# A change to a kernel

A Trainium2 kernel in raw Bass. Each change is traced through the code before it is run; then its result is given, and at the end why.

## The inputs

From the reference program:

~~~python
D_MODEL = 1024
BATCH = 1
SEQ = 1024
DEPTH = 1
N_HEADS = 8
HEAD_DIM = 64
N_KV_HEADS = 2
GROUP = N_HEADS // N_KV_HEADS
ATTN_WIDTH = N_HEADS * HEAD_DIM
KV_WIDTH = 2 * N_KV_HEADS * HEAD_DIM
N_NSA_BRANCHES = 3
CMP_BLOCK = 32
CMP_STRIDE = 16
CMP_HIDDEN = 64
SEL_BLOCK = 64
SEL_TOP_N = 16
WINDOW = 512
Q_BLOCK = 128
POOL_GROUPS = 4
POOL_GROUP_DIM = 128
POOL_WIDTH = POOL_GROUPS * POOL_GROUP_DIM
POOL_WINDOWS = (2, 4, 8, 16)
N_MIXERS = 2
D_FF = 4 * D_MODEL
IN_WIDTH = ATTN_WIDTH + N_NSA_BRANCHES * KV_WIDTH + N_NSA_BRANCHES * N_HEADS + POOL_WIDTH + N_MIXERS * D_MODEL
EPS = 1e-6
NEG = -1e30
FORCE = 1e6
kernel_name = "nsa_pool_gated_hybrid"
_drawn_inputs = setup_inputs
def setup_inputs(seed: int = 0) -> dict:
    key = jax.random.key(seed)
    ks = jax.random.split(key, 16)
    def nrm(k, shape, fan_in):
        return jax.random.normal(k, shape, jnp.float32) * (fan_in ** -0.5)
    def gain(k, shape):
        return 1.0 + 0.02 * jax.random.normal(k, shape, jnp.float32)
    return {
        "x": jax.random.normal(ks[0], (BATCH, SEQ, D_MODEL), jnp.float32),
        "norm1_g": gain(ks[1], (DEPTH, D_MODEL)),
        "w_in": nrm(ks[2], (DEPTH, D_MODEL, IN_WIDTH), D_MODEL),
        "cmp_pe": 0.02 * jax.random.normal(ks[3], (DEPTH, 2, CMP_BLOCK, HEAD_DIM), jnp.float32),
        "cmp_w1": nrm(ks[4], (DEPTH, 2, CMP_BLOCK, HEAD_DIM, CMP_HIDDEN), CMP_BLOCK * HEAD_DIM),
        "cmp_w2": nrm(ks[5], (DEPTH, 2, CMP_HIDDEN, HEAD_DIM), CMP_HIDDEN),
        "w_attn_proj": nrm(ks[6], (DEPTH, ATTN_WIDTH, D_MODEL), ATTN_WIDTH),
        "w_pool": nrm(ks[7], (DEPTH, POOL_GROUPS, POOL_GROUP_DIM, POOL_GROUP_DIM), POOL_GROUP_DIM),
        "pool_scale": gain(ks[8], (DEPTH, POOL_WIDTH)),
        "w_pool_proj": nrm(ks[9], (DEPTH, POOL_WIDTH, D_MODEL), POOL_WIDTH),
        "w_out": nrm(ks[10], (DEPTH, D_MODEL, D_MODEL), D_MODEL),
        "norm2_g": gain(ks[11], (DEPTH, D_MODEL)),
        "w_ff1": nrm(ks[12], (DEPTH, D_MODEL, D_FF), D_MODEL),
        "w_ff2": nrm(ks[13], (DEPTH, D_FF, D_MODEL), D_FF),
        "final_g": gain(ks[14], (D_MODEL,)),
    }
def setup_inputs(seed=0):
    import zlib
    import numpy as np
    out = dict(_drawn_inputs(seed))
    spreads = {}
    factors = {'norm1_g': 4.742,
     'cmp_pe': 200.0,
     'pool_scale': 18.338,
     'norm2_g': 13.312,
     'final_g': 23.653}
    for name, (base, spread) in spreads.items():
        noise = np.random.default_rng([zlib.crc32(name.encode()), seed]).standard_normal(out[name].shape)
        drawn = base * np.exp(spread * noise) if base else spread * noise
        out[name] = __import__('jax').numpy.asarray(drawn.astype(out[name].dtype))
    for name, factor in factors.items():
        out[name] = (out[name] * factor).astype(out[name].dtype)
    return out
~~~

## The kernel

This version passes the check below. Parts that the changes do not touch are left out, as marked.

~~~python
import concourse.bass as bass
from concourse import mybir
from contextlib import ExitStack
def hybrid_trunk(nc, x, norm1_g, w_in, cmp_pe, cmp_w1, cmp_w2, w_attn_proj, w_pool, pool_scale,
                 w_pool_proj, w_out, norm2_g, w_ff1, w_ff2, final_g, out):
    f32 = mybir.dt.float32
    f32r = mybir.dt.float32r
    ALU = mybir.AluOpType
    ACT = mybir.ActivationFunctionType
    P = 128
    S, D = x.shape[1], x.shape[2]
    KT = D // P
# ... lines 13 to 36 left out
    PAIRS = FF // (2 * P)
    RP = 2
    ROUNDS = PAIRS // RP
    I_B11, I_B21, I_T2, I_T1, I_T3, I_B22, I_T4, N_PROD = 0, 1, 2, 3, 4, 5, 6, 7
# ... lines 41 to 57 left out
    with ctx:
# ... lines 59 to 205 left out
        for part in range(2):
            for j in range(HK):
                for name in ("A11", "A12", "A22", "S1", "S2", "S3", "S4"):
                    if j < HK - 1 or name in ("A11", "S3"):
                        home = free_tiles.pop(0)
                    elif name in ("A12", "S1", "S2"):
# ... lines 212 to 215 left out
                    if part and name in ("S1", "S2", "S3", "S4"):
# ... lines 217 to 224 left out
        for q in range(RP):
            for c, name in enumerate(("A11", "A12", "A22", "S1", "S2", "S3", "S4")):
                for part in range(2):
                    hid[name, q, part] = at(f"h{name}_{q}_{part}", [P, HALF], hid_homes[q][2 * c + part], f32r)
                if name in ("S1", "S2", "S3", "S4"):
# ... lines 230 to 235 left out
        RING = 4
        ring_hi = [at(f"ring_hi{c}", [P, HK, P], WHI + TILE * ((2 + c) % RING), f32r) for c in range(RING)]
        ring_lo = [at(f"ring_lo{c}", [P, HK, P], WLO + TILE * ((2 + c) % RING), f32r) for c in range(RING)]
        b11, b12, b21, b22 = (raw[c][:] for c in range(4))
        source = {I_B11: b11, I_B21: b21, I_T2: t2[:], I_T1: b11, I_T3: b12, I_B22: b22, I_T4: t2[:]}
# ... lines 241 to 342 left out
        def last_done(c):
            return 2 * N5 + DONE_ROUND * (ROUNDS - 1) + RP * N_PROD + c + 1
# ... lines 345 to 352 left out
        N_LAST = item(ROUNDS - 1, RP * N_PROD)
# ... lines 354 to 357 left out
        def weights_of(g):
            if g >= N_LAST + RING:
                return last_hi[:, g - N_LAST - RING], last_lo[:, g - N_LAST - RING]
            return ring_hi[g % RING][:], ring_lo[g % RING][:]
# ... lines 362 to 365 left out
        HID_AT = {I_T2: 0, I_T3: 1, I_B22: 2, I_T4: 3}
        HID_NAME = ("A11", "A22", "A12", "S1")
        HID_LO = ("A11", "A22", "A12", "S2", "S1", "S3", "S4")
# ... lines 369 to 374 left out
        HI_ORDER = [(name, j) for j in range(HK) for name in ("A11", "S3")] + \
                   [(name, j) for j in range(HK) for name in ("A12", "A22", "S1", "S2", "S4")]
        LO_ORDER = [(name, j) for j in range(HK) for name in ("A11", "S3")] + \
                   [(name, j) for j in range(HK) for name in ("A12", "S2", "S1", "S4", "A22")]
        RAW_ORDER = [("S3", j) for j in range(HK)] + [(name, j) for j in range(HK) for name in ("S1", "S2", "S4")]
        PRODUCTS = (("A11", "X"), ("A12", "Z"), ("S2", "X"), ("S1", "Y"), ("S3", "X"), ("S4", "Y"), ("A22", "X"))
# ... lines 381 to 399 left out
        def _(sp):
# ... lines 401 to 420 left out
            def load_unit(n):
                if n < N1:
                    load(n, w_in_u[:, :, bass.ds(proj_col(n), P)], n % 2)
                elif n < N3:
# ... lines 425 to 578 left out
            def load_down(m, split):
                sp.wait_ge(w_lo, split)
                sp.dma_start(raw_dn[m % 4][:], w_ff2_u[:, HK * (ROUNDS - 1):HK * ROUNDS, m * P:(m + 1) * P]).then_inc(dn_in[m % 4], 16)
            N_SETS = SETS * (ROUNDS - 1) + RP
# ... lines 583 to 587 left out
            for n in range(1, N_SETS):
# ... lines 589 to 595 left out
                sp.wait_ge(w_lo, past + I_B22 + 1)
                load_set(n, 3)
            for m in range(KT):
                load_down(m, N5 + N_LAST - N_PROD + (I_T3, I_T3, I_T4, I_T4)[m] + 1 if m < 4 else N5 + N_LAST + m - 4 + 1)
# ... lines 600 to 605 left out
            for b in range(4):
                for e in range(2):
                    sp.wait_ge(added[b][e], 16 * QUADS * (ROUNDS - 1))
# ... lines 609 to 620 left out
        def _(pool):
# ... lines 622 to 685 left out
            for r in range(ROUNDS - 1):
# ... lines 687 to 697 left out
        def _(act):
# ... lines 699 to 891 left out
            def item_hi(g):
                n, i = divmod(g, N_PROD)
                if g < N_LAST:
                    if i in (I_B11, I_B21):
                        act.wait_ge(up_in[2 * i], 16 * (n + 1))
                    if i == I_B22:
                        act.wait_ge(up_in[3], 16 * (n + 1))
                    if i in (I_T1, I_T2, I_T3, I_T4):
                        act.wait_ge(t_ready, 4 * n + {I_T1: 1, I_T2: 2, I_T3: 3, I_T4: 4}[i])
# ... lines 901 to 905 left out
                elif g < RING:
                    act.wait_ge(u_done, 2 * N5)
                elif g < N_LAST + RING:
                    act.wait_ge(u_done, item_done(g - RING))
# ... lines 910 to 912 left out
            def op_high(name, j):
                dst = ops[name, j, 0][:]
                if name in ("S1", "S2", "S4"):
                    act.wait_ge(op_raw, RAW_ORDER.index((name, j)) + 1)
                    nc.scalar.activation(dst, raws[name, j][:], ACT.Copy).then_inc(op_hi, 1)
                elif name == "S3":
                    act.wait_ge(op_raw, RAW_ORDER.index((name, j)) + 1)
                    nc.scalar.activation(dst, raws[name, j][:], ACT.Copy, scale=g2[:, j:j + 1]).then_inc(op_hi, 1)
                else:
                    m, h = {"A11": (j, 0), "A12": (j + HK, 0), "A22": (j + HK, 1)}[name]
                    act.wait_ge(res[h], m + 1)
                    nc.scalar.activation(dst, xT[:, m, h * HALF:(h + 1) * HALF], ACT.Copy, scale=g2[:, m:m + 1]).then_inc(op_hi, 1)
            def pre_product(j):
                nc.scalar.activation(raws["S1", j][:], xT[:, j, HALF:], ACT.Copy, scale=g2[:, j:j + 1]).then_inc(pre_ready, 1)
            COPY_AT = {0: (0, "X"), I_T2: (1, "X"), I_T1: (2, "Y"), I_T4: (3, "X")}
            def copy_up(p, i):
                r, q = divmod(p, RP)
                b, which = COPY_AT[i]
                act.wait_ge(u_done, up_done(p, i))
                if r:
                    act.wait_ge(added[b][q], 16 * QUADS * r)
                nc.scalar.activation(sums[b][q][:], up_bank(p, which), ACT.Copy).then_inc(copied, 1)
            def square_x(m, h):
                act.wait_ge(sq_sum, 2 * m + h)
                nc.scalar.activation(sqt[:], xT[:, m, h * HALF:(h + 1) * HALF], ACT.Square).then_inc(sq_ready, 1)
            for m in range(KT):
                n = N4 + m
                if m < KT - 1:
                    split_hi(n + 1, (n + 1) % 2, raw_need(n + 1))
                else:
                    item_hi(0)
                    item_hi(1)
                j = m % HK
                if m < HK:
                    op_high("A11", j)
                    act.wait_ge(res[1], m + 1)
                    if j < HK - 1:
                        pre_product(j)
                    op_high("S3", j)
                else:
                    op_high("A12", j)
                    if j == HK - 1:
                        pre_product(j)
                    square_x(m, 0)
                    op_high("A22", j)
                    if j == HK - 1:
                        item_hi(2)
                    for name in ("S1", "S2"):
                        op_high(name, j)
                    if j == HK - 1:
                        item_hi(3)
                        copy_up(0, 0)
                    op_high("S4", j)
                    square_x(m, 1)
            def copy_down(r, d, i, e):
                b, which = COPY_AT[i]
                act.wait_ge(u_done, down_done(r, d, i, e))
                if d:
                    act.wait_ge(added[b][e], 16 * (QUADS * r + d))
                else:
                    act.wait_ge(hid_sum, 4 * (RP * r + e + 1))
                    act.wait_ge(hid_lo, hid_counts(RP * r + e)[0] + 3)
                nc.scalar.activation(sums[b][e][:], down_bank(r, d, which, e), ACT.Copy).then_inc(copied, 1)
            def hidden_hi(p, c):
                t = sums[SUM_TILE[c]][p % RP][:]
                act.wait_ge(relued, 4 * p + c + 1)
                nc.scalar.activation(t, t, ACT.Square).then_inc(squared, 1)
                if c < 3 or p >= PAIRS - RP:
                    if p == 1 and c == 0:
                        act.wait_ge(st_res, 16 * HALVES)
                    act.wait_ge(squared, 4 * p + c + 1)
                    nc.scalar.activation(hid[HID_NAME[c], p % RP, 0][:], t, ACT.Copy).then_inc(hid_hi, 1)
            def hidden_sums_hi(p, names):
                for name in names:
                    act.wait_ge(hid_sum, 4 * p + ("S1", "S2", "S4", "S3").index(name) + 1)
                    nc.scalar.activation(hid[name, p % RP, 0][:], hid_raw[name, p % RP][:], ACT.Copy).then_inc(hid_hi, 1)
            def root2_of():
                for h in range(2):
                    act.wait_ge(ms_done, 2)
                    nc.scalar.activation(inv2[:, h * HALF:(h + 1) * HALF], psU[:, 2 + h], ACT.Sqrt, scale=1.0 / D, bias=epsb[:]).then_inc(root2, 1)
            for r in range(ROUNDS):
                for k in range(SETS if r < ROUNDS - 1 else RP):
                    p, d = RP * r + k, k - RP
                    for i in range(N_PROD):
                        g = item(r, N_PROD * k + i)
                        tail = i == 0 and 1 <= k <= RP and r < ROUNDS - 1
# ... lines 999 to 1010 stand in the diff
                        if p == 0 and i == I_T2:
# ... lines 1012 to 1018 stand in the diff
                cols = slice(h * HALF, (h + 1) * HALF)
                act.wait_ge(res[h], KT + m + 1)
                if m and (i - 2) % KT and i >= 2:
                    act.wait_ge(fin_add, (i - 2) - (i - 2) // KT)
                nc.scalar.activation(sqf[:, i % 2] if m else sqs[:, h], xF[:, m, cols], ACT.Square).then_inc(fin_sq, 1)
                act.wait_ge(fin_sq, i + 1)
                if i < HALVES - 1:
                    nc.scalar.activation(xF[:, m, cols], xF[:, m, cols], ACT.Copy, scale=gf[:, m:m + 1]).then_inc(fin_x, 1)
            def root_f(h):
                act.wait_ge(fin_ss, h + 1)
                nc.scalar.activation(msq[:, 4 * h:4 * h + 4], sum_bank(h), ACT.Sqrt, scale=1.0 / D, bias=epsb[:]).then_inc(fin_rms, 1)
            def result(t):
                act.wait_ge(fin_r, t // 4 + 1)
                act.wait_ge(fin_t, TURNS.index(t) + 1)
                if t >= 4:
                    act.wait_ge(st_out[t % 4], 32)
                for c in range(2):
                    nc.scalar.activation(ost[:, t % 4, c * HALF:(c + 1) * HALF], fin_half(t, c), ACT.Copy,
                                         scale=msq[:, t:t + 1]).then_inc(fin_o[1], 1)
            for m in range(RING, KT):
                item_hi(N_LAST + m)
            for i in range(HALVES):
                square_f(i)
                if i == KT + 1:
                    root_f(0)
                if i in (KT + 3, KT + 5):
                    result(i - KT - 2)
            root_f(1)
            for t in (5, 7):
                result(t)
        @block.vector
        def _(dve):
            count = [0]
            def link(ins):
                count[0] += 1
                ins.then_inc(chain_v, 1)
                dve.wait_ge(chain_v, count[0])
            def split_lo(n, slot):
                dve.wait_ge(w_hi, n + 1)
                nc.vector.tensor_tensor(wlo[:, slot], wraw[:, slot], whi[:, slot].bitcast(f32), ALU.subtract).then_inc(w_lo, 1)
            def split_lo_gate(n, slot):
                dve.wait_ge(w_hi, n + 1)
                nc.vector.tensor_tensor(whi[:, slot, :, 32:32 + NG], wraw[:, slot, :, 0:NG], whi[:, slot, :, 0:NG].bitcast(f32),
                                        ALU.subtract).then_inc(w_lo, 1)
            def normalize(t):
                dve.wait_ge(rms_ready, t + 1)
                nc.vector.reciprocal(msq[:, t:t + 1], msq[:, t:t + 1]).then_inc(rstd_ready, 1)
                dve.wait_ge(rstd_ready, t + 1)
                xs = xt[:, t, :].rearrange("p (h n) -> p h n", h=2)
                nc.vector.scalar_tensor_tensor(out=xs, in0=xs, scalar=msq[:, t:t + 1], in1=g1b,
                                               op0=ALU.mult, op1=ALU.mult).then_inc(xs_ready, 1)
            def h_low(t):
                for q in range(2):
                    dve.wait_ge(h_hi, 2 * t + q + 1)
                    last = nc.vector.tensor_tensor(alo[:, 4 * q:4 * q + 4, t * P:(t + 1) * P],
                                                   turn_bank(t, q).rearrange("p (k t) -> p k t", k=4),
                                                   ahi[:, 4 * q:4 * q + 4, t * P:(t + 1) * P].bitcast(f32), ALU.subtract)
                last.then_inc(h_lo, 1)
            dve.wait_ge(consts, 2)
            dve.wait_ge(g1_ps, 1)
            for t in range(3):
                normalize(t)
            h_low(0)
            normalize(3)
            h_low(1)
            h_low(2)
            split_lo(0, 0)
            h_low(3)
            normalize(4)
            normalize(5)
            split_lo(1, 1)
            h_low(4)
            normalize(6)
            h_low(5)
            normalize(7)
            h_low(6)
            dve.wait_ge(gain_t, 1)
            nc.vector.tensor_copy(gcol[:], psU[:, 3, 0:GAINS]).then_inc(gain_ready, 1)
            h_low(7)
            def evac_proj(n, slot, col, reuse=None):
# ... lines 1099 to 1165 left out
            for n in range(N1):
                if n + 1 == U_GATE:
                    split_lo_gate(n + 1, (n + 1) % 2)
                elif n:
# ... lines 1170 to 1351 left out
            def combine(g):
                n, i = divmod(g, N_PROD)
                if g >= N_LAST or i > I_T1:
                    return
                if i == 0:
                    dve.wait_ge(up_in[1], 16 * (n + 1))
                    nc.vector.tensor_tensor(b11, b12, b11, ALU.subtract).then_inc(t_ready, 1)
                elif i == 1:
                    dve.wait_ge(t_ready, 4 * n + 1)
                    dve.wait_ge(up_in[3], 16 * (n + 1))
                    nc.vector.tensor_tensor(t2[:], b11, b22, ALU.subtract).then_inc(t_ready, 1)
                elif i == 2:
                    nc.vector.tensor_tensor(b12, b22, b12, ALU.subtract).then_inc(t_ready, 1)
                else:
                    dve.wait_ge(t_ready, 4 * n + 2)
                    nc.vector.tensor_tensor(t2[:], b21, t2[:], ALU.add).then_inc(t_ready, 1)
            def op_rawly(name, j):
                m = j + HK
                dst = raws[name, j][:]
                if name == "S3":
                    nc.vector.tensor_tensor(dst, xT[:, j, 0:HALF], xT[:, j, HALF:], ALU.subtract).then_inc(op_raw, 1)
                    return
                if name == "S1":
                    dve.wait_ge(pre_ready, j + 1)
                    src, other, col, op1 = xT[:, m, HALF:], dst, m, ALU.add
                elif name == "S2":
                    dve.wait_ge(op_raw, RAW_ORDER.index(("S1", j)) + 1)
                    src, other, col, op1 = xT[:, j, 0:HALF], raws["S1", j][:], j, ALU.subtract
                else:
                    dve.wait_ge(op_raw, RAW_ORDER.index(("S2", j)) + 1)
                    src, other, col, op1 = xT[:, m, 0:HALF], raws["S2", j][:], m, ALU.add
                nc.vector.scalar_tensor_tensor(out=dst, in0=src, scalar=g2[:, col:col + 1], in1=other,
                                               op0=ALU.mult, op1=op1).then_inc(op_raw, 1)
            def op_low(name, j):
                dve.wait_ge(op_hi, HI_ORDER.index((name, j)) + 1)
                hi, lo = ops[name, j, 0][:].bitcast(f32), ops[name, j, 1][:]
                if name in ("S1", "S2", "S4"):
                    nc.vector.tensor_tensor(lo, raws[name, j][:], hi, ALU.subtract).then_inc(op_lo, 1)
                    return
                if name == "S3":
# ... lines 1392 to 1408 left out
            for m in range(KT):
# ... lines 1410 to 1412 left out
                else:
                    item_lo(0)
                    combine(0)
# ... lines 1416 to 1421 left out
                if m < HK:
                    op_rawly("S3", j)
                    dve.wait_ge(op_raw, j + 1)
                    op_low("S3", j)
                    continue
                if j == HK - 1:
                    combine(1)
                op_rawly("S1", j)
                op_rawly("S2", j)
                if j == HK - 1:
                    item_lo(2)
                    combine(2)
                op_rawly("S4", j)
                op_low("S2", j)
                if j == HK - 1:
                    item_lo(3)
                    combine(3)
                op_low("S1", j)
                op_low("S4", j)
                op_low("A22", j)
                add_square(m, 1)
            def norm2_factor(h):
                cols = slice(h * HALF, (h + 1) * HALF)
                dve.wait_ge(root2, h + 1)
                nc.vector.reciprocal(inv2[:, cols], inv2[:, cols]).then_inc(inv_ready, 1)
            SUM_BANK = ("Z", "X", "Y", "X")
            def add_up(p, i):
                c = SUM_AT[i]
                t = sums[SUM_TILE[c]][p % RP][:]
                dve.wait_ge(copied, copied_up(p, (0, 2, 1)[c]))
                dve.wait_ge(u_done, up_done(p, i))
                nc.vector.tensor_tensor(t, up_bank(p, SUM_BANK[c]), t, ALU.add).then_inc(summed, 1)
            def relu(p, c):
                r, q = divmod(p, RP)
                t = sums[SUM_TILE[c]][q][:]
                if not p:
                    dve.wait_ge(inv_ready, 1 + c % 2)
                if c == 3:
                    dve.wait_ge(u_done, up_done(p, I_T4))
                    if r:
                        dve.wait_ge(added[3][q], 16 * QUADS * r)
                    src = up_bank(p, "X")
                else:
                    dve.wait_ge(summed, summed_up(p, c))
                    src = t
                nc.vector.scalar_tensor_tensor(out=t, in0=src, scalar=0.0, in1=inv2[:, tokens(c)], op0=ALU.max,
                                               op1=ALU.mult).then_inc(relued, 1)
            def hidden_lo(p, c):
                name = HID_NAME[c]
                done = hid_counts(p)[0] + c + 1
                dve.wait_ge(hid_hi, done)
                nc.vector.tensor_tensor(hid[name, p % RP, 1][:], sums[SUM_TILE[c]][p % RP][:],
                                        hid[name, p % RP, 0][:].bitcast(f32), ALU.subtract).then_inc(hid_lo, 1)
            def hidden_sums(p, names):
                q = p % RP
                a11, a12, a22, a21 = (sums[b][q][:] for b in range(4))
                s1, s2, s3, s4 = (hid_raw[name, q][:] for name in ("S1", "S2", "S3", "S4"))
                for name in names:
                    if name == "S1":
                        dve.wait_ge(squared, 4 * p + 4)
                        nc.vector.tensor_tensor(s1, a21, a22, ALU.add).then_inc(hid_sum, 1)
                    elif name == "S2":
                        dve.wait_ge(hid_sum, 4 * p + 1)
                        nc.vector.tensor_tensor(s2, a11, s1, ALU.subtract).then_inc(hid_sum, 1)
                    elif name == "S3":
                        nc.vector.tensor_tensor(s3, a11, a21, ALU.subtract).then_inc(hid_sum, 1)
                    else:
                        dve.wait_ge(hid_sum, 4 * p + 2)
                        nc.vector.tensor_tensor(s4, a12, s2, ALU.add).then_inc(hid_sum, 1)
            def hidden_sums_lo(p, names):
                q = p % RP
                for name in names:
                    dve.wait_ge(hid_hi, hid_count(p, name))
                    nc.vector.tensor_tensor(hid[name, q, 1][:], hid_raw[name, q][:], hid[name, q, 0][:].bitcast(f32),
                                            ALU.subtract).then_inc(hid_lo, 1)
            def add_down(r, d, i, e):
                c = SUM_AT[i]
                t = sums[SUM_TILE[c]][e][:]
                dve.wait_ge(copied, copied_down(r, d, (0, 2, 1)[c], e))
                dve.wait_ge(u_done, down_done(r, d, i, e))
                nc.vector.tensor_tensor(t, down_bank(r, d, SUM_BANK[c], e), t, ALU.add).then_inc(summed, 1)
            for r in range(ROUNDS):
                for k in range(SETS if r < ROUNDS - 1 else RP):
                    p, d = RP * r + k, k - RP
                    for i in range(N_PROD):
                        g = item(r, N_PROD * k + i)
# ... lines 1508 to 1514 stand in the diff
                            combine(g - 1 + RING)
                        if k < RP and i in SUM_AT:
                            if i != I_T4:
                                add_up(p, i)
                            if p == 0 and i == I_T3:
                                relu(p, 0)
                            if p or i != I_B21:
                                relu(p, SUM_AT[i])
                        if k < RP and i == I_T4:
                            hidden_lo(p, 2)
                        if k >= RP and i in SUM_AT and i != I_T4:
                            for e in range(2):
# ... lines 1527 to 1533 stand in the diff
                        if tail:
                            hidden_sums_lo(p - 1, ("S3", "S4"))
                        if p == 0 and i in (I_T2, I_T1):
                            norm2_factor(i == I_T1)
                        if k < RP and i == (I_T2 if p else I_T3):
                            hidden_lo(p, 0)
                        if k < RP and i == I_T3:
                            hidden_lo(p, 1)
                        if k < RP and i == I_T4 and r == ROUNDS - 1:
                            hidden_lo(p, 3)
            def add_square_f(i):
                h, m = divmod(i, KT)
                if m:
                    dve.wait_ge(fin_sq, i + 1)
                    if m > 1:
                        dve.wait_ge(fin_add, i - h - 1)
                    nc.vector.tensor_tensor(sqs[:, h], sqs[:, h], sqf[:, i % 2], ALU.add).then_inc(fin_add, 1)
            def inverse_f(h):
                dve.wait_ge(fin_rms, h + 1)
                nc.vector.reciprocal(msq[:, 4 * h:4 * h + 4], msq[:, 4 * h:4 * h + 4]).then_inc(fin_r, 1)
                dve.wait_ge(fin_r, h + 1)
            def result(t):
                dve.wait_ge(fin_t, TURNS.index(t) + 1)
                if t >= 4:
                    dve.wait_ge(st_out[t % 4], 32)
                for c in range(2):
                    nc.vector.tensor_scalar(ost[:, t % 4, c * HALF:(c + 1) * HALF], fin_half(t, c), msq[:, t:t + 1], None,
                                            ALU.mult).then_inc(fin_o[0], 1)
            for m in range(RING, KT):
                item_lo(N_LAST + m)
            for i in range(HALVES):
                m, h = i % KT, i // KT
                cols = slice(h * HALF, (h + 1) * HALF)
                if i == HALVES - 1:
                    add_square_f(i - 1)
                dve.wait_ge(ld_res[i % 4], 16 * (i // 4 + 1))
                dve.wait_ge(u_done, last_done(i))
                nc.vector.tensor_tensor(xF[:, m, cols], psU[:, i % 4], xF[:, m, cols], ALU.add).then_inc(res[h], 1)
                if 0 < i < HALVES - 1:
                    add_square_f(i - 1)
                if i == KT + 2:
                    inverse_f(0)
                if i in (KT + 3, KT + 5):
                    result(i - KT - 3)
            dve.wait_ge(res[1], 2 * KT)
            dve.wait_ge(fin_add, 2 * (KT - 1) - 1)
            nc.vector.tensor_scalar(sqf[:, 0], xF[:, KT - 1, HALF:], gf[:, KT - 1:KT], None, ALU.mult).then_inc(fin_last, 1)
            inverse_f(1)
            for t in (4, 6):
                result(t)
        @block.tensor
        def _(pe):
            def three(ps, slot, k, w, hi, lo, cols, start, stop):
                nc.tensor.matmul(ps, whi[:, slot, w], hi[:, k, cols], start=start, stop=False)
                nc.tensor.matmul(ps, whi[:, slot, w], lo[:, k, cols], start=False, stop=False)
                return nc.tensor.matmul(ps, wlo[:, slot, w], hi[:, k, cols], start=False, stop=stop)
            def unit(n, slot, hi, lo, bank, before):
                pe.wait_ge(w_lo, n + 1)
                for h in range(2):
                    part(h, 0, KT, slot, hi, lo, bank, before)
            def part(h, k0, k1, slot, hi, lo, bank, before=None):
                for k in range(k0, k1):
                    if before:
                        before(h, k)
                    last = three(psU[:, bank + h], slot, k, k, hi, lo, slice(h * HALF, (h + 1) * HALF), k == 0, k == KT - 1)
                if k1 == KT:
                    last.then_inc(u_done, 1)
            pe.wait_ge(consts, 1)
            def keep_clock(n):
                for _ in range(n):
                    nc.tensor.matmul(psU[:, 0, 0:P], ident[:], ones[:], start=True, stop=True)
            keep_clock(1)
            pe.wait_ge(g1_in, 16)
            for h in range(2):
                last = nc.tensor.matmul(psU[:, 2 + h], ones[0:1, :], g1row[:, h * HALF:(h + 1) * HALF], start=True, stop=True)
            last.then_inc(g1_ps, 1)
            def turn_x(t):
                pe.wait_ge(xs_ready, t + 1)
                if t >= 2:
                    pe.wait_ge(h_lo, t - 1)
# ... lines 1614 to 1710 left out
            for n in range(N1):
# ... lines 1712 to 1714 left out
                elif n == U_GATE:
# ... lines 1716 to 1897 left out
            def up_product(p, i):
# ... lines 1899 to 1906 left out
                elif i == 0:
                    pe.wait_ge(copied, copied_down(r - 1, 0, 3, q))
                elif i == I_B21 and r:
                    pe.wait_ge(summed, summed_down(r - 1, 1, 0, q))
                elif i == I_T2:
                    pe.wait_ge(copied, copied_up(p, 0))
                elif i == I_T1 and r:
                    pe.wait_ge(summed, summed_down(r - 1, 1, 2, q))
                elif i == I_T3:
                    pe.wait_ge(copied, copied_up(p, 1))
                elif i == I_B22:
                    pe.wait_ge(copied, copied_up(p, 2))
                elif i == I_T4:
                    pe.wait_ge(summed, summed_up(p, 1))
                first, more = i in (0, I_B21, I_T1), i in (I_T2, I_T3, I_B22, I_T4)
# ... lines 1922 to 1929 left out
            def down_product(r, d, i, e):
# ... lines 1931 to 1938 left out
                elif i == 0 and r:
                    pe.wait_ge(copied, copied_down(r - 1, 1, 3, e))
                elif i == 0:
                    pe.wait_ge(root2, 2)
                elif i == I_B21:
                    pe.wait_ge(summed, summed_down(r, 0, 0, e) if d else summed_up(RP * r + e, 0))
                elif i == I_T2:
                    pe.wait_ge(copied, copied_down(r, d, 0, e))
                elif i == I_T1:
                    pe.wait_ge(summed, summed_down(r, 0, 2, e) if d else summed_up(RP * r + e, 2))
                elif i == I_T3:
                    pe.wait_ge(copied, copied_down(r, d, 1, e))
                elif i == I_B22:
# ... lines 1952 to 1954 left out
                first, more = i in (0, I_B21, I_T1), i in (I_T2, I_T3, I_B22, I_T4)
# ... lines 1956 to 1964 left out
            def down_part(g, h, ps, first):
                hi, lo = weights_of(g)
                for k in range(HK):
                    q, t = divmod(k, 2)
                    name = (("A11", "A12"), ("S1", "A22"))[h][t]
                    if first:
                        pe.wait_ge(hid_lo, hid_count(RP * (ROUNDS - 1) + q, name))
# ... lines 1972 to 1980 left out
            for r in range(ROUNDS):
# ... lines 1982 to 1986 left out
                if r == ROUNDS - 1:
# ... lines 1988 to 1992 left out
            def last_turn(t, k0, k1):
                h = t // 4
                for k in range(k0, k1):
                    if t == 1 and k == 0:
                        pe.wait_ge(fin_rms, 1)
                    elif 2 <= t < 6 and k == 0:
                        pe.wait_ge(fin_o[t % 2], 2 * (t // 2))
                    elif t == 7 and k % 4 == 0:
                        pe.wait_ge(res[1], KT + 7 + k // 4)
                    elif t == 6 and k == 4:
                        pe.wait_ge(res[1], KT + 6)
                    elif t == 6 and k == 0:
# ... lines 2005 to 2029 left out
            for i in range(HALVES):
# ... lines 2031 to 2033 left out
                if i < 2:
                    pe.wait_ge(copied, copied_down(ROUNDS - 2, 1, 3, i))
                elif i < 4:
# ... lines 2037 to 2078 left out
~~~

## The check

Each version is built for the chip and then run in the instruction-level simulator with its race detector on. The run must end, and the outputs must be finite and agree with the reference within bounds. A version can fail by a data race, a semaphore race, a deadlock, NaN or inf, wrong values, a read of memory that it has not written, or a refusal by the build. The simulator fills memory that was never written with NaN and refuses most reads of bytes that still belong to an earlier tile. The race detector takes semaphore waits and drains, with what follows from them, as order. Queue order serves between TensorE's matmuls and transposes, except in the row-tile case below; on another engine it does not order a compute instruction's write after an earlier compute instruction's read, whatever the distance. It also counts as data races, when nothing orders them, two engines on one PSUM bank and 32-partition quadrant, reads included; two matmuls from different row tiles of one tiling mode into one bank and quadrant; and two Pool instructions in which different Q7 cores both read or both write the same 16 partitions, the cores being counted from each operand's start partition. A wait on an engine's compute instruction covers its earlier compute instructions. Most reads of SBUF or PSUM bytes last written under another tensor's name are refused, padding included.

## Change 1, to the kernel above

~~~diff
--- before.py
+++ after.py
@@ -999,12 +999,15 @@
                         if k < RP and i in (0, I_T2, I_T1) and p + i:
                             copy_up(p, i)
                         if tail and k == RP:
-                            hidden_sums_hi(p - 1, ("S2", "S1"))
-                        if k >= RP and i in COPY_AT:
                             for e in range(2):
                                 copy_down(r, d, i, e)
-                        if tail and k == RP:
-                            hidden_sums_hi(p - 1, ("S3", "S4"))
+                            hidden_sums_hi(p - 1, ("S2", "S1", "S3", "S4"))
+                        elif k >= RP and i in COPY_AT:
+                            for e in range(2):
+                                copy_down(r, d, i, e)
+                        last = k == RP - 1 and i == I_T4 and r < ROUNDS - 1
+                        if last:
+                            hidden_hi(p, HID_AT[i])
                         item_hi(g + RING)
                         if tail and k < RP:
                             hidden_sums_hi(p - 1, ("S2", "S1", "S3", "S4"))
@@ -1012,7 +1015,7 @@
                             root2_of()
                         if p == 0 and i == I_T3:
                             hidden_hi(p, 0)
-                        if k < RP and i in HID_AT and p + HID_AT[i]:
+                        if k < RP and i in HID_AT and p + HID_AT[i] and not last:
                             hidden_hi(p, HID_AT[i])
             def square_f(i):
                 h, m = divmod(i, KT)
@@ -1508,7 +1511,9 @@
                         tail = i == 0 and 1 <= k <= RP and r < ROUNDS - 1
                         if tail and k == RP:
                             hidden_sums(p - 1, ("S1", "S2", "S4"))
-                            hidden_sums_lo(p - 1, ("S2", "S1"))
+                            hidden_sums_lo(p - 1, ("S2",))
+                            combine(g - 2 + RING)
+                            hidden_sums_lo(p - 1, ("S1",))
                             hidden_sums(p - 1, ("S3",))
                         if tail:
                             item_lo(g - 1 + RING)
@@ -1527,7 +1532,8 @@
                                 add_down(r, d, i, e)
                         if k >= RP or i != I_T4 or r == ROUNDS - 1:
                             item_lo(g + RING)
-                            combine(g + RING)
+                            if k != RP - 1 or i != I_B22 or r == ROUNDS - 1:
+                                combine(g + RING)
                         if tail and k < RP:
                             hidden_sums(p - 1, ("S1", "S2", "S4", "S3"))
                             hidden_sums_lo(p - 1, ("S2", "S1"))
~~~

### Trace

1. The hunks, in the diff's order.
 - ACT, round loop, `tail and k == RP`: both `copy_down(r, d, i, e)` calls move ahead of every `hidden_sums_hi`. The pairs ("S2", "S1") and ("S3", "S4") become one call after them. Touches `sums`, the down banks, `hid[..., 0]`, `copied`, `hid_hi`, and waits on `hid_sum`, `hid_lo`, `u_done`, `added`.
 - ACT, same hunk: `last` is k == RP-1, i == I_T4, r < ROUNDS-1. On it `hidden_hi(p, 3)` goes ahead of `item_hi(g + RING)`. Touches `squared`, `relued`, `sums`.
 - ACT, second hunk: the old place of `hidden_hi` is skipped when `last`.
 - DVE, `tail and k == RP`: `hidden_sums_lo` is split into S2 and S1, with `combine(g - 2 + RING)` between. Touches `hid_hi`, `hid_lo`, `t_ready`, `b12`.
 - DVE, last hunk: `combine(g + RING)` is skipped at k == RP-1, i == I_B22, r < ROUNDS-1.

2. Constants. D_FF = 4096 and P = 128 give PAIRS = 16, RP = 2, ROUNDS = 8. N_PROD is 7, in the order B11 0, B21 1, T2 2, T1 3, T3 4, B22 5, T4 6. RING = 4. At k = RP = 2 in round 0, p = 2 and d = 0, so `p - 1` is pair 1.

3. Last hunk: is a combine lost or doubled? At k = 1, i = 5, `g + RING` is the next set's index 2, the in-place `b12 = b22 - b12` that raises `t_ready` to 4n+3. At k = 2, i = 0, g has grown by 2, so `g - 2 + RING` is the same item. Index 3 follows at the tail's `combine(g - 1 + RING)`. At k = 1, i = 6 the outer condition `k >= RP or i != I_T4 or r == ROUNDS - 1` is already false, so nothing overtakes. The order 0, 1, 2, 3 is kept, and each `t_ready` number keeps its meaning.

4. Does the later combine leave `item_hi` short? `t_ready` 4n+3 is awaited by I_T3, index 4, which ACT handles as `item_hi(g + RING)` at k = 2, i = 0. At k = 1, i = 5 and i = 6 ACT handles indices 2 and 3, needing 4n+2 and 4n+1, raised by then. The need for 4n+3 arises only after ACT's tail work; what DVE must get through before that is taken up in step 7.

5. Is `t2` overwritten under a read? `item_lo` for index 2 sits at k = 1, i = 5, before the combine of index 3. Between them `hidden_sums` S2 executes `dve.wait_ge(hid_sum, 4 * p + 1)`, a wait on the DVE S1 instruction, which covers the earlier ones on that engine. That orders the write.

6. `hidden_hi(p, 3)` ahead of `item_hi`. For round 0, p = 1: it waits `relued` 4·1+3+1 = 8, from DVE's `relu(1, 3)` at i = 6, which waits `up_done(p, I_T4)`. PE runs that product with item index 6, split at i = 2 on both engines. DVE needs nothing from ACT's later `item_hi` of index 3 before that relu. With c = 3 and p < PAIRS-RP only the square is issued, so `hid_hi` does not move, and `squared` keeps its order. The guard `not last` removes the second call. No cycle comes from this.

7. The first ACT hunk: can the moved copies meet their waits? For d = 0 `copy_down` takes the else branch: `act.wait_ge(hid_sum, 4 * (RP * r + e + 1))` and a wait on `hid_lo`.
 - e = 0, r = 0: `hid_sum` >= 4. Pair 0's four sums are written by DVE at k = 1, i = 0, with `hidden_sums(p - 1, ("S1", "S2", "S4", "S3"))`. This can be met.
 - e = 1, r = 0: `hid_sum` >= 8, so all four of pair 1's sums, S3 among them, must be finished.
 Only `hidden_sums` increments `hid_sum` in the printed code, once per sum. DVE at k = 2, i = 0 runs:
 `hidden_sums(p - 1, ("S1", "S2", "S4"))`, bringing the count to 4 + 3 = 7;
 `hidden_sums_lo(p - 1, ("S2",))`, which begins with `dve.wait_ge(hid_hi, hid_count(p, name))`;
 then combine, S1's low part, and only afterwards `hidden_sums(p - 1, ("S3",))`, the eighth increment.

8. Who raises `hid_hi` for S2 of pair 1? Only ACT's `hidden_sums_hi(p - 1, ("S2", "S1", "S3", "S4"))`, which in the new text stands after both `copy_down` calls. Before it ACT has issued, for pair 1, only the three `hidden_hi` copies with c = 0, 1, 2. `HID_LO` lists S2 fourth, after A11, A22, A12. The body of `hid_count` is left out, but the wait guards DVE's read of `hid["S2", 1, 0]`, and a count met by the first three copies would not cover that write.
 ACT therefore stands at `hid_sum` >= 8 with the value 7. DVE stands at `hid_hi` for S2, whose increment is behind ACT's wait.

9. Can anything else break the cycle? PE writes neither semaphore in printed code. The Trainium skill's PSUM page says that ScalarE and VectorE queues are strict FIFO, so neither queue can step past its stalled wait. In the old text `hidden_sums_hi(p - 1, ("S2", "S1"))` came before the copies, needing `hid_sum` of only 6 and 5; DVE could then finish S2 and S1 low and issue S3, giving 8. That order is what the hunk removes.

10. The remaining place: merging S3 and S4 behind S2 and S1 keeps the `hid_hi` order S2, S1, S3, S4, and the new operands are the same tiles on the same engines. No separate fault there.

11. Weighing. The combine move and the early square close. The moved copies form a two-engine cycle: ACT needs the S3 sum, DVE needs the S2 high part first, and each is queued behind the other's wait. It is met in round 0 at k = 2, i = 0, on every schedule, before any result is stored. The forecast is a deadlock.

Verdict before the run: it deadlocks (chance of passing: 3 in 100).

### Result

The version deadlocked.

~~~text
DeadlockException: Deadlock detected!
simulate(): machine quiescent with 32 timeline(s) still parked — deadlock:
  core 0 I-1267: parked on SemWait { wait: SyncWait { sync_type: semaphore, id: 212, ant_name: Some("summed"), wait_mode: sem_ge_imm, wait_value: Some(7), wait_reg: None }, receive_overhead_ns: 8 }
  core 0 I-12866: parked on SemWait { wait: SyncWait { sync_type: semaphore, id: 221, ant_name: Some("hid_lo"), wait_mode: sem_ge_imm, wait_value: Some(11), wait_reg: None }, receive_overhead_ns: 29 }
  core 0 I-2951: parked on SemWait { wait: SyncWait { sync_type: semaphore, id: 222, ant_name: Some("hid_sum"), wait_mode: sem_ge_imm, wait_value: Some(8), wait_reg: None }, receive_overhead_ns: 4 }
  core 0 I-6653: parked on SemWait { wait: SyncWait { sync_type: semaphore, id: 220, ant_name: Some("hid_hi"), wait_mode: sem_ge_imm, wait_value: Some(11), wait_reg: None }, receive_overhead_ns: 7 }
[cut]
~~~

## Trying a fix

Steps 7 and 8 found this: ACT is parked on `hid_sum` at 8, DVE on `hid_hi` at 11, S2 of pair 1. PE is likely the `hid_lo` 11 waiter. The repair must issue S3's sum before DVE's first `hidden_sums_lo`, which keeps the copies early.

~~~diff
--- before.py
+++ after.py
@@ -1511,9 +1511,8 @@
                         tail = i == 0 and 1 <= k <= RP and r < ROUNDS - 1
                         if tail and k == RP:
-                            hidden_sums(p - 1, ("S1", "S2", "S4"))
+                            hidden_sums(p - 1, ("S1", "S2", "S4", "S3"))
                             hidden_sums_lo(p - 1, ("S2",))
                             combine(g - 2 + RING)
                             hidden_sums_lo(p - 1, ("S1",))
-                            hidden_sums(p - 1, ("S3",))
                         if tail:
                             item_lo(g - 1 + RING)
~~~

All four sums of pair 1 need only `squared` and earlier sums, so `hid_sum` reaches 8 without ACT's high parts. ACT can then copy and raise `hid_hi` to 11. The order of increments stays S1, S2, S4, S3, as for the other pair. The remaining risks are left-out storage shared with `hid_raw["S3", 1]`, a PE product order that holds up a down copy, and a race hidden by the deadlock; they look small. Chance of passing: 85 in 100.

The patched version passed the check.

The run confirms that issuing S3's sum ahead of `hidden_sums_lo` ends the deadlock; the patched version was not run on a chip. It cures the fault and adds no wait. Given up is the early start of S2's low part and the moved `combine`, which now follow S3's sum. ACT's `hidden_sums_hi(p - 1, ("S2", "S1"))` between the two copies is another likely place to mend: it needs `hid_sum` of only 6 and 5. So the "must" in the try above is too strong. PE as the `hid_lo` waiter rests on left-out lines.

## Why change 1 failed

The deciding rule is that an instruction behind a stalled wait cannot supply the increment that the wait needs. It comes from the code's waits and the Trainium skill's PSUM page, by which ScalarE and VectorE queues are strict FIFO. Before the change, ACT issued the high parts of S2 and S1 ahead of both copies, so DVE could go on to S3's sum. A chip would hang too (not run).

The trace in hindsight. Steps 7 and 8 decided it, and they hold. Step 8 did not have the body of `hid_count` and reasoned that its value must lie past the three copies; the message's `hid_hi` value of 11 confirms that, being 7 + 3 + 1. Step 9 correctly named the old order as what had protected the kernel. Step 1 lists `added` among the waits of the moved copies; with d = 0 they take the branch that does not wait on it, which changes nothing in the forecast. No second fault showed. The moved `combine`, the early square and both early copies stay in the patched version, so its pass agrees with steps 3 to 6.

To carry over. When a copy is moved ahead of other work on an in-order engine, compute the value its waits need and check whether the last increment depends, through another engine's queue, on work now behind it.
